# A change to a kernel

A Trainium2 kernel in raw Bass. Each change is traced through the code before it is run; then its result is given, and at the end why.

## The inputs

From the reference program:

~~~python
D_MODEL = 1024
BATCH = 1
SEQ = 256
DEPTH = 2
CHUNK = 64
N_A_LAYERS = DEPTH // 2
N_B_LAYERS = DEPTH - N_A_LAYERS
HEAD_DIM = 64
MIX_WIDTH = D_MODEL
MEM_HEADS = 4
MEM_WIDTH = MEM_HEADS * HEAD_DIM
MIXER_WIDTH = MIX_WIDTH - MEM_WIDTH
POOL_WINDOWS = (2, 4, 8, 16)
POOL_GROUPS = len(POOL_WINDOWS)
POOL_GROUP_WIDTH = MIXER_WIDTH // POOL_GROUPS
ATTN_HEADS = MIXER_WIDTH // HEAD_DIM
KV_HEADS = 4
GQA_GROUP = ATTN_HEADS // KV_HEADS
WINDOW = 128
WINDOW_CHUNKS = WINDOW // CHUNK
ROT_DIM = HEAD_DIM // 4
ROPE_THETA = 500000.0
D_FF = ((8 * D_MODEL // 3 + 127) // 128) * 128
N_MEM = 256
EPS = 1e-6
NEG_INF = -1e30
kernel_name = 'hybrid_pool_swa_sink_yoco_encoder'
_drawn_inputs = setup_inputs
def setup_inputs(seed: int = 0) -> dict:
    key = jax.random.key(seed)
    ks = jax.random.split(key, 26)
    def nrm(k, shape, fan_in):
        return jax.random.normal(k, shape, jnp.float32) * (fan_in ** -0.5)
    def gain(k, shape):
        return 1.0 + 0.05 * jax.random.normal(k, shape, jnp.float32)
    start = jax.random.randint(ks[2], (BATCH, 1), 0, 4096, dtype=jnp.int32) * CHUNK
    positions = (start + jnp.arange(SEQ, dtype=jnp.int32)[None, :]).astype(jnp.int32)
    return {
        'x': jax.random.normal(ks[0], (BATCH, SEQ, D_MODEL), jnp.float32),
        'mem': jax.random.normal(ks[1], (BATCH, N_MEM, D_MODEL), jnp.float32),
        'positions': positions,
        'ffn1_norm': gain(ks[3], (DEPTH, D_MODEL)),
        'ffn1_w_gate_up': nrm(ks[4], (DEPTH, D_MODEL, 2 * D_FF), D_MODEL),
        'ffn1_w_down': nrm(ks[5], (DEPTH, D_FF, D_MODEL), D_FF),
        'mix_norm': gain(ks[6], (DEPTH, D_MODEL)),
        'w_in': nrm(ks[7], (DEPTH, D_MODEL, MIX_WIDTH), D_MODEL),
        'w_out': nrm(ks[8], (DEPTH, MIX_WIDTH, D_MODEL), MIX_WIDTH),
        'pool_w': nrm(ks[9], (N_A_LAYERS, POOL_GROUPS, POOL_GROUP_WIDTH, POOL_GROUP_WIDTH), POOL_GROUP_WIDTH),
        'pool_scale': gain(ks[10], (N_A_LAYERS, MIXER_WIDTH)),
        'attn_q_norm': gain(ks[11], (N_B_LAYERS, HEAD_DIM)),
        'attn_sinks': 0.5 * jax.random.normal(ks[12], (N_B_LAYERS, ATTN_HEADS), jnp.float32),
        'kv_norm': gain(ks[13], (D_MODEL,)),
        'w_kv': nrm(ks[14], (D_MODEL, 2 * KV_HEADS * HEAD_DIM), D_MODEL),
        'k_norm': gain(ks[15], (HEAD_DIM,)),
        'mem_norm': gain(ks[16], (DEPTH, D_MODEL)),
        'w_mem_kv': nrm(ks[17], (DEPTH, D_MODEL, 2 * MEM_WIDTH), D_MODEL),
        'mem_q_norm': gain(ks[18], (DEPTH, HEAD_DIM)),
        'mem_k_norm': gain(ks[19], (DEPTH, HEAD_DIM)),
        'ffn2_norm': gain(ks[20], (DEPTH, D_MODEL)),
        'ffn2_w_gate_up': nrm(ks[21], (DEPTH, D_MODEL, 2 * D_FF), D_MODEL),
        'ffn2_w_down': nrm(ks[22], (DEPTH, D_FF, D_MODEL), D_FF),
    }
def setup_inputs(seed=0):
    import zlib
    import numpy as np
    out = dict(_drawn_inputs(seed))
    spreads = {}
    factors = {'attn_q_norm': 8.0,
     'attn_sinks': 8.0,
     'kv_norm': 7.912,
     'k_norm': 8.0,
     'mem_norm': 8.0,
     'mem_q_norm': 8.0,
     'mem_k_norm': 8.0}
    for name, (base, spread) in spreads.items():
        noise = np.random.default_rng([zlib.crc32(name.encode()), seed]).standard_normal(out[name].shape)
        drawn = base * np.exp(spread * noise) if base else spread * noise
        out[name] = __import__('jax').numpy.asarray(drawn.astype(out[name].dtype))
    for name, factor in factors.items():
        out[name] = (out[name] * factor).astype(out[name].dtype)
    return out
~~~

## The kernel

This version passes the check below. Parts that the changes do not touch are left out, as marked.

~~~python
from contextlib import ExitStack
import numpy as np
import concourse.bass as bass
from concourse import mybir
F32 = mybir.dt.float32
F32R = mybir.dt.float32r
I32 = mybir.dt.int32
ALU = mybir.AluOpType
ACT = mybir.ActivationFunctionType
AX = mybir.AxisListType
P = 128
D = 1024
S = 256
NT = S // P
KC = D // P
FF = ((8 * D // 3 + 127) // 128) * 128
FB = 256
STEPS = FF // FB
# ... lines 19 to 26 left out
GC = GW // 2
# ... lines 28 to 31 left out
EPS = 1e-6
# ... lines 33 to 44 stand in the diff
    return float(a), float(b), float(2 * np.pi - a - b)
STAGES = [("ffn0", 0), ("mkv0", 2), ("z0b", 2), ("z0a", 2), ("out0", 4), ("ffn1", 0), ("kv", 2),
          ("ffn2", 0), ("z1a", 2), ("mkv1", 2), ("z1b", 2), ("out1", 4), ("ffn3", 0)]
COLUMN_HALF = {"mkv0": 0, "mkv1": 0, "kv": 0, "z0a": 0, "z0b": 1, "z1a": 0, "z1b": 1}
def weight_slots():
    used = [0] * SLOTS
    base = 0
    units = {}
# ... lines 53 to 70 left out
UNIT = weight_slots()
# ... lines 72 to 75 left out
FOLLOWING = {name: after for (name, _), (after, _) in zip(STAGES, STAGES[1:] + [(None, 0)])}
GAIN_ROWS = [("ffn1_norm", 0, 2), ("mem_norm", 2, 2), ("mix_norm", 4, 2), ("ffn2_norm", 6, 2), ("kv_norm", 8, 1)]
GAINS = 9
FIRST_GAINS = 2
# ... lines 80 to 90 left out
HEADTS = [("mq0", 7, 1), ("mk0", 6, 0), ("k1", 6, 2), ("mk1", 1, 3)]
QUERIES = [(0, 0), (0, 1), (1, 0), (1, 1)]
QUERY_BANK = (6, 7, 1, 3)
ROUNDS = [("mem", 0, 0, MEMH, 2 * P), ("mem", 1, 0, MEMH, 2 * P),
          ("band", 0, 0, 8, P), ("band", 1, 0, 8, P), ("band", 0, 8, 4, P), ("mem", 0, 0, MEMH, 2 * P),
          ("band", 1, 8, 4, P), ("mem", 1, 0, MEMH, 2 * P)]
# ... lines 97 to 103 stand in the diff
def shape_constants():
    ident = np.eye(P, dtype=np.float32)
# ... lines 106 to 123 left out
def encoder_kernel(nc, a, out):
    with ExitStack() as ctx:
        def sb(name, shape, dt=F32):
            return ctx.enter_context(nc.sbuf_tensor(name, shape, dt))
        def sem(name):
            return ctx.enter_context(nc.semaphore(name))
        ps = ctx.enter_context(nc.psum_tensor("ps", [P, 8, 512], F32))
        w_raw = [sb(f"w_raw{s}", [P, 4, 512]) for s in range(SLOTS)]
        w_hi = [sb(f"w_hi{s}", [P, 4, 512], F32R) for s in range(SLOTS)]
        w_lo = [sb(f"w_lo{s}", [P, 4, 512], F32R) for s in range(SLOTS)]
        h = sb("h", [P, NT, D])
# ... lines 135 to 144 stand in the diff
        endT_lo = sb("endT_lo", [P, 2, NT, P], F32R)
        kv_sb = sb("kv_sb", [P, NT, 512])
# ... lines 147 to 155 left out
        qT = shared[:, 0:8 * S].rearrange("p (n t) -> p n t", n=8)
        probs = sb("probs", [P, 2, SOFT])
# ... lines 158 to 163 stand in the diff
        v_mixed = sb("v_mixed", [P, KVH * HD])
# ... lines 165 to 187 left out
        gain_col = sb("gain_col", [P, GAINS * KC])
# ... lines 189 to 192 left out
        gains_landed = [sem(f"gains_landed{g}") for g in range(2)]
        gains_turned = sem("gains_turned")
        gains_ready = sem("gains_ready")
# ... lines 196 to 200 left out
        first_x_lo = [sem(f"first_x_lo{t}") for t in range(NT)]
# ... lines 202 to 205 left out
        lo_ready = [sem(f"lo_ready{s}") for s in range(SLOTS)]
        weights_used = [sem(f"weights_used{s}") for s in range(SLOTS)]
        row_summed = sem("row_summed")
        row_scaled = sem("row_scaled")
# ... lines 210 to 212 left out
        split_lo = [[sem(f"split_lo{t}{b}") for b in range(2)] for t in range(NT)]
# ... lines 214 to 220 stand in the diff
        h_ready = [[sem(f"h_ready{t}{b}") for b in range(2)] for t in range(NT)]
        mkv_done = sem("mkv_done")
        mkv_ready = sem("mkv_ready")
        kv_done = sem("kv_done")
        kv_ready = sem("kv_ready")
# ... lines 226 to 258 left out
        def product_done(eng, t, first_done, count, unit):
            if t == 0:
                eng.wait_ge(first_done, count)
            else:
                all_used(eng, unit)
# ... lines 264 to 278 left out
        def split_no(name):
            return SPLITS.index(name) + 1
# ... lines 281 to 294 left out
        def row_scale(name, t):
            c = SUMS.index(name) * NT + t
            return row_rs[:, c:c + 1]
        def row_scaled_no(name, t):
            return SUMS.index(name) * NT + t + 1
# ... lines 300 to 305 left out
            return QUERIES.index((n, t)) + 1
# ... lines 307 to 313 stand in the diff
            kind, t, h0, nh, width = ROUNDS[r]
            return [(w * (nh // 2) + q, w, q, 2 * q + w) for w in range(2) for q in range(nh // 2)]
        def score_view(r):
            kind, t, h0, nh, width = ROUNDS[r]
            bank = ROUND_BANK[r]
# ... lines 319 to 512 left out
        def _(act):
# ... lines 514 to 550 left out
            def split(name, t, b):
                if name in SCALES:
                    act.wait_ge(scaled[t][b], scale_no(name, t, b))
                    src = scaled_view(t, b)
                else:
                    act.wait_ge(turned[t][b], turn_no(name))
# ... lines 557 to 576 stand in the diff
                    first_x_hi[0] if part == 0 else split_hi[0][0], 1)
            def split_gained(part):
                if part == 0:
                    act.wait_ge(first_turned[1], 1)
                else:
                    act.wait_ge(turned[1][0], turn_no("H0"))
                for kk in range(2):
                    k = 2 * part + kk
                    ins = nc.scalar.activation(tr_hi["main"][:, k, P:S], first_turned_view(1, part)[:, kk, :], ACT.Copy,
                                               scale=first_gain(k))
                ins.then_inc(first_x_hi[1] if part == 0 else split_hi[1][0], 1)
            def ffn(f, norm, after, behind=None):
# ... lines 589 to 637 stand in the diff
                    split(into, 0, 0)
                    row_sum(after, 0)
# ... lines 640 to 643 left out
            def head_copy(y):
                name, bank, g = HEADTS[y]
# ... lines 646 to 697 left out
            act.dma_start(ident[:, :], a["c_ident"]).then_inc(ident_landed, 16)
            act.dma_start(gain_rows[0], a["ffn1_norm"].rearrange("l (k p) -> (l k) p", p=P)).then_inc(gains_landed[0], 16)
            act.wait_ge(ones_ready, 1)
            nc.scalar.activation(table_scratch[:, :], table_scratch[:, :], ACT.Silu)
# ... lines 702 to 719 stand in the diff
# ... lines 720 to 765 left out
            split("H45", 0, 0)
            split("H45", 0, 1)
# ... lines 768 to 773 stand in the diff
# ... lines 774 to 807 left out
        def _(dve):
# ... lines 809 to 827 left out
            def low_first(k):
                s, _ = UNIT["ffn0", k // 4]
                if k % 2:
                    dve.wait_ge(hi_ready[s], k % 4 // 2 + 1)
                else:
                    dve.wait_ge(first_hi, k // 2 + 1)
                nc.vector.tensor_tensor(w_lo[s][:, k % 4, :], w_raw[s][:, k % 4, :], w_hi[s][:, k % 4, :].bitcast(F32),
                                        ALU.subtract).then_inc(lo_ready[s] if k % 2 else first_lo, 1)
            def low_unit(name, m, halves=(0, 1)):
                low(name, UNIT[name, m], unit_part(name, m)[1], halves)
            def scale(name, t, b):
                g = SPLIT_GAIN[name] * KC + 4 * b
                dve.wait_ge(turned[t][b], turn_no(name))
                if name == "H45":
                    dve.wait_ge(split_lo[t][b], split_no("K45"))
                    dve.wait_ge(split_hi[t][b], split_no("K45"))
                nc.vector.tensor_tensor(scaled_view(t, b), turned_view(name, t, b),
                                        gain_col[:, g:g + 4].unsqueeze(2).to_broadcast([P, 4, P]),
                                        ALU.mult).then_inc(scaled[t][b], 1)
            def split(name, t, b):
                dest = SPLIT_INTO.get(name, "main")
                hi = tr_hi[dest][:, 4 * b:4 * b + 4, t * P:(t + 1) * P]
                lo = tr_lo[dest][:, 4 * b:4 * b + 4, t * P:(t + 1) * P]
                dve.wait_ge(split_hi[t][b], split_no(name))
                nc.vector.tensor_tensor(lo, scaled_view(t, b) if name in SCALES else turned_view(name, t, b),
                                        hi.bitcast(F32), ALU.subtract).then_inc(split_lo[t][b], 1)
# ... lines 854 to 867 left out
                nc.vector.tensor_tensor(tr_lo["main"][:, first_half(part), 0:P], scaled_view(0, 0)[:, first_half(part), :],
                                        tr_hi["main"][:, first_half(part), 0:P].bitcast(F32), ALU.subtract).then_inc(
                    first_x_lo[0] if part == 0 else split_lo[0][0], 1)
            def split_gained(part):
                if part == 0:
                    dve.wait_ge(first_x_hi[1], 1)
                else:
                    dve.wait_ge(split_hi[1][0], split_no("H0"))
                for kk in range(2):
                    k = 2 * part + kk
                    ins = nc.vector.scalar_tensor_tensor(
                        out=tr_lo["main"][:, k, P:S], in0=first_turned_view(1, part)[:, kk, :], scalar=first_gain(k),
                        in1=tr_hi["main"][:, k, P:S].bitcast(F32), op0=ALU.mult, op1=ALU.subtract)
                ins.then_inc(first_x_lo[1] if part == 0 else split_lo[1][0], 1)
# ... lines 882 to 903 stand in the diff
            def ffn(f, norm, after, behind=None):
                name = f"ffn{f}"
# ... lines 906 to 965 stand in the diff
                split(into, 1, 0)
                split(into, 1, 1)
            def kv_copy(dst, done, ready, base, name, norm, bank, t):
                product_done(dve, t, done, base // NT + 1, UNIT[name, 1])
                dve.wait_ge(row_scaled, row_scaled_no(norm, t))
                nc.vector.tensor_scalar(dst[:, t, :], ps[:, bank + t, :], row_scale(norm, t), None,
                                        ALU.mult).then_inc(ready, 1)
# ... lines 973 to 1074 left out
            def output(r):
# ... lines 1076 to 1078 left out
                nc.vector.tensor_tensor(
# ... lines 1080 to 1082 left out
                    ALU.mult).then_inc(o_ready, 1)
            def split_out(name, l, after):
                r = SUM_STAGES.index(f"out{l}")
# ... lines 1086 to 1113 stand in the diff
            split_first(1)
# ... lines 1115 to 1125 stand in the diff
            def pool_output(t):
                for g in range(GROUPS):
                    dve.wait_ge(pool_y_done, t + 1)
                    nc.vector.scalar_tensor_tensor(
# ... lines 1130 to 1132 left out
                        op0=ALU.mult, op1=ALU.mult).then_inc(pool_y_ready, 1)
# ... lines 1134 to 1158 left out
            split("Y0", 1, 1)
            low_unit("out0", 2)
# ... lines 1161 to 1179 stand in the diff
                nc.vector.tensor_copy(v_mixed[CHUNK:P, :], kv_sb[CHUNK:P, 0, 256:512]).then_inc(mixed_ready, 1)
# ... lines 1181 to 1235 left out
        def _(pe):
# ... lines 1237 to 1241 left out
            def turn_first(t, part):
                pe.wait_ge(first_x_landed[t] if part == 0 else x_landed[t][0], 16)
                for kk in range(2):
                    k = 2 * part + kk
                    mm = pe.transpose(first_turned_view(t, part)[:, kk, :], h[:, t, k * P:(k + 1) * P], ident[:, :])
                mm.then_inc(first_turned[t] if part == 0 else turned[t][0], 1)
            def turn_h(name, t, b):
                if name == "H0":
                    pe.wait_ge(x_landed[t][b], 16)
                else:
                    pe.wait_ge(h_ready[t][b], STEP_OF[name])
                turn(name, h, t, b)
# ... lines 1254 to 1296 stand in the diff
                pe.matmul(dst, x_hi, wl, start=False, stop=False)
                return pe.matmul(dst, x_lo, wh, start=False, stop=stop)
            def product(units, turn, t, dst, src, split_name, wait_src, hook=None, chunks=range(KC)):
                for k in chunks:
                    s, c = units[k // 4]
                    kk = k % 4
                    if hook is not None:
                        hook(k)
                    if wait_src and kk == 0:
                        pe.wait_ge(split_lo[t][k // 4], split_no(split_name))
                    if t == 0 and kk % 2 == 0:
                        pe.wait_ge(lo_ready[s], (c + turn) * 2 + (kk // 2 + 1))
# ... lines 1309 to 1313 left out
            def projection(name, src, split_name, bank, done, t, hook=None):
                mm = product((UNIT[name, 0], UNIT[name, 1]), 0, t, ps[:, bank, :], src, split_name, True, hook)
                if t == 0:
                    mm.then_inc(done, 1)
            def late_tile(name):
                def hook(k):
                    if k == 2:
                        turn_h(name, 1, 0)
                    elif k == 4:
                        turn_h(name, 1, 1)
                return hook
            def ffn(f, norm, after, first_hook=None):
# ... lines 1326 to 1344 stand in the diff
                        pe.wait_ge(actT_lo_ready, c0 + c + 1)
                    pe.wait_ge(lo_ready[s], (used + c) * 2 + (fc + 1))
                    for t in range(NT):
                        xh, xl = actT_hi[:, fc, t, :], actT_lo[:, fc, t, :]
                        wh = [w_hi[s][:, 2 * fc + n, :] for n in range(2)]
                        wl = [w_lo[s][:, 2 * fc + n, :] for n in range(2)]
# ... lines 1351 to 1358 left out
                def end_bank(t, n):
                    s, used = UNIT[name, "end"]
                    for fc in range(2):
                        if (t, n) == (0, 0):
                            pe.wait_ge(lo_ready[s], used * 2 + (fc + 1))
                        mm = three(ps[:, SUM_BANK + 2 * t + n, :], endT_hi[:, fc, t, :], endT_lo[:, fc, t, :],
                                   w_hi[s][:, 2 * fc + n, :], w_lo[s][:, 2 * fc + n, :], False, fc == 1)
                        if (t, n) == (1, 1):
                            mm.then_inc(weights_used[s], 1)
                    if (t, n) != (1, 1):
                        mm.then_inc(sum_done, 1)
# ... lines 1370 to 1410 stand in the diff
                end_bank(0, 1)
                if after is None:
# ... lines 1413 to 1516 left out
            def out_ends(l, after, first=None, second=None):
# ... lines 1518 to 1527 left out
                out_part(l, 1, 0, 1, third)
# ... lines 1529 to 1535 stand in the diff
            def keep_warm(n):
                for _ in range(n):
# ... lines 1538 to 1540 left out
            pe.wait_ge(gains_landed[0], 16)
# ... lines 1542 to 1549 stand in the diff
            z0b = ("z0b", "main", "H2")
# ... lines 1551 to 1586 left out
            pe.wait_ge(split_lo[0][1], split_no("Y0"))
            out_part(0, 0, 1, 0)
            out_part(0, 1, 0, 0)
            pe.wait_ge(split_lo[1][1], split_no("Y0"))
# ... lines 1591 to 1598 stand in the diff
                if k == 6:
# ... lines 1600 to 1708 left out
~~~

## The check

Each version is built for the chip and then run in the instruction-level simulator with its race detector on. The run must end, and the outputs must be finite and agree with the reference within bounds. A version can fail by a data race, a semaphore race, a deadlock, NaN or inf, wrong values, a read of memory that it has not written, or a refusal by the build. The simulator fills memory that was never written with NaN and refuses most reads of bytes that still belong to an earlier tile.

## Change 1, to the kernel above

~~~diff
--- before.py
+++ after.py
@@ -33,12 +33,14 @@
 NEG_INF = -1e30
 SM_SCALE = HD ** -0.5
 SLOTS = 3
-WARM_PRODUCTS = (7, 3)
+WARM_PRODUCTS = (7, 4)
 MAGIC = 1.5 * 2.0 ** 23
 SUM_BANK = 0
 GU_BANK = 4
 TR_BANK = 6
-FIRST_BANKS = ((SUM_BANK, TR_BANK + 1), (SUM_BANK + 2, SUM_BANK + 3))
+FIRST_BANKS = ((SUM_BANK, SUM_BANK + 1), (SUM_BANK + 2, SUM_BANK + 3))
+RS_BANK = SUM_BANK + 1
+KV_BANK = GU_BANK + 2
 def two_pi_parts():
     a = np.floor(2 * np.pi * 2 ** 9) / 2 ** 9
     b = np.floor((2 * np.pi - a) * 2 ** 22) / 2 ** 22
@@ -97,7 +99,7 @@
 LAYER_ROUNDS = [(0, 2), (2, 8)]
 Z_ORDER = [(0, 1), (0, 0), (1, 0), (1, 1)]
 ROUND_BANK = (6, 4, 4, 6, 4, 6, 4, 6)
-Y_BANK = {("Y0", 0, 0): 0, ("Y0", 0, 1): 1, ("Y0", 1, 0): 2, ("Y0", 1, 1): 3,
+TURN_BANK = {("H0", 0, 1): 0, ("H0", 1, 1): 2, ("Y0", 0, 0): 0, ("Y0", 0, 1): 1, ("Y0", 1, 0): 2, ("Y0", 1, 1): 3,
           ("Y1", 0, 0): 0, ("Y1", 0, 1): 3, ("Y1", 1, 0): 2, ("Y1", 1, 1): 7}
 SMALL_LOADS = 23
 SOFT = 1024
@@ -135,10 +137,12 @@
         z = sb("z", [P, NT, D])
         ycat = sb("ycat", [P, NT, D])
         twice_keys = ycat[:, :, 0:KVH * 2 * HD].rearrange("p t (n w d) -> p t n w d", n=KVH, w=2)
-        tr_hi = {n: sb(f"{n}T_hi", [P, KC, S], F32R) for n in ("main", "side", "y")}
-        tr_lo = {n: sb(f"{n}T_lo", [P, KC, S], F32R) for n in ("main", "side", "y")}
-        silu_g = sb("silu_g", [P, NT, FB])
-        act_f = sb("act_f", [P, NT, FB])
+        both = sb("mainT", [P, KC, 2, S], F32R)
+        tr_hi = {n: sb(f"{n}T_hi", [P, KC, S], F32R) for n in ("side", "y")}
+        tr_lo = {n: sb(f"{n}T_lo", [P, KC, S], F32R) for n in ("side", "y")}
+        tr_hi["main"], tr_lo["main"] = both[:, :, 0, :], both[:, :, 1, :]
+        gate_up_f = sb("gate_up_f", [P, 2, 2, S])
+        silu_g, act_f = gate_up_f[:, 0, :, :], gate_up_f[:, 1, :, :]
         actT_hi = sb("actT_hi", [P, 2, NT, P], F32R)
         actT_lo = sb("actT_lo", [P, 2, NT, P], F32R)
         endT_hi = sb("endT_hi", [P, 2, NT, P], F32R)
@@ -158,6 +162,7 @@
         pT = sb("pT", [P, 2, SOFT])
         gain_rows = [pT[0:FIRST_GAINS * KC, 0, 0:P], pT[0:(GAINS - FIRST_GAINS) * KC, 0, P:2 * P]]
         squares = probs[:, 1, :]
+        rs_rows = pT[:, 1, 0:S]
         pooledT = [kv_sb[0:GC, :, :].rearrange("p t n -> p (t n)").rearrange("p (c t) -> p c t", c=8),
                    kT[0:GC, :, :].rearrange("p h t -> p (h t)").rearrange("p (c t) -> p c t", c=8)]
         ident = sb("ident", [P, P])
@@ -214,7 +219,12 @@
         gu_done = sem("gu_done")
         silu_ready = sem("silu_ready")
         act_ready = sem("act_ready")
-        act_turned = sem("act_turned")
+        parts_copied = sem("parts_copied")
+        gate_summed = sem("gate_summed")
+        up_summed = sem("up_summed")
+        gate_ready = sem("gate_ready")
+        rs_turned = sem("rs_turned")
+        rs_ready = sem("rs_ready")
         actT_hi_ready = sem("actT_hi_ready")
         actT_lo_ready = sem("actT_lo_ready")
         sum_done = sem("sum_done")
@@ -307,7 +317,7 @@
         def head_no(name):
             return HEADSUMS.index(name) + 1
         def turn_bank(name, t, b):
-            return TR_BANK + 1 if name == "M" else Y_BANK.get((name, t, b), SUM_BANK + 2 * t + b)
+            return TURN_BANK.get((name, t, b), SUM_BANK + 2 * t + b)
         def turned_view(name, t, b):
             return ps[:, turn_bank(name, t, b), :].rearrange("p (k t) -> p k t", k=4)
         def slots(r):
@@ -557,20 +567,29 @@
                     src = turned_view(name, t, b)
                 nc.scalar.copy(tr_hi[SPLIT_INTO.get(name, "main")][:, 4 * b:4 * b + 4, t * P:(t + 1) * P],
                                src).then_inc(split_hi[t][b], 1)
-            def silu(f, c, t, norm):
-                s, used = UNIT[f"ffn{f}", "gate"][1]
-                if t == 0:
+            def parts(f, c, fb):
+                if fb == 0:
                     act.wait_ge(gu_done, f * STEPS + c + 1)
                 else:
+                    s, used = UNIT[f"ffn{f}", "gate"][1]
                     act.wait_ge(weights_used[s], (used + c) * 2 + 2)
-                if isinstance(c, int) and c == 0:
-                    act.wait_ge(row_scaled, row_scaled_no(norm, t))
-                nc.scalar.activation(silu_g[:, t, :], ps[:, GU_BANK + t, 0:FB], ACT.Silu,
-                                     scale=row_scale(norm, t)).then_inc(silu_ready, 1)
-            def actT_high(e):
-                act.wait_ge(act_turned, e + 1)
+                if not isinstance(c, int) or c > 0:
+                    act.wait_ge(actT_lo_ready, f * STEPS + c)
+                nc.scalar.copy(gate_up_f[:, :, fb, :],
+                               ps[:, GU_BANK + 2 * fb:GU_BANK + 2 * fb + 2, S:2 * S]).then_inc(parts_copied, 1)
+            def silu(f, c, fb):
+                act.wait_ge(gate_ready, (f * STEPS + c) * 2 + (fb + 1))
+                nc.scalar.activation(silu_g[:, fb, :], silu_g[:, fb, :], ACT.Silu).then_inc(silu_ready, 1)
+            def scale_rows(f):
+                act.wait_ge(rs_turned, f + 1)
+                nc.scalar.copy(rs_rows, ps[:, RS_BANK, 0:S]).then_inc(rs_ready, 1)
+            def actT_high(f, c):
+                s, used = UNIT[f"ffn{f}", "down"]
+                act.wait_ge(act_ready, (f * STEPS + c) * 2 + 2)
+                if not isinstance(c, int) or c > 0:
+                    act.wait_ge(weights_used[s], (used + c) * 2)
                 nc.scalar.copy(actT_hi[:, :, :, :].rearrange("p c t n -> p (c t n)"),
-                               ps[:, TR_BANK, :]).then_inc(actT_hi_ready, 1)
+                               act_f[:, :, :].rearrange("p c n -> p (c n)")).then_inc(actT_hi_ready, 1)
             def split_first(part):
                 act.wait_ge(first_scaled, part + 1)
                 nc.scalar.copy(tr_hi["main"][:, first_half(part), 0:P], scaled_view(0, 0)[:, first_half(part), :]).then_inc(
@@ -589,49 +608,62 @@
                 name = f"ffn{f}"
                 gate = UNIT[name, "gate"]
                 e0 = f * STEPS
-                def step(c, first=False, mem=False):
-                    if not first:
-                        high(name, UNIT[name, "down"], None, turn=c - 1)
-                    if first and f == 0:
-                        high(name, gate[0], 0, (0,), turn=c + 1)
-                    silu(f, c, 0, norm)
-                    if first and f == 0:
-                        high(name, gate[0], 0, (1,), turn=c + 1)
-                    if not first:
-                        actT_high(e0 + c - 1)
+                def first_step():
+                    if f == 0:
+                        high(name, gate[0], 0, (0,), turn=1)
+                    scale_rows(f)
+                    if f == 0:
+                        act.wait_ge(gains_turned, 2)
+                        nc.scalar.copy(gain_col[:, FIRST_GAINS * KC:GAINS * KC],
+                                       ps[:, RS_BANK, S:S + (GAINS - FIRST_GAINS) * KC]).then_inc(gains_ready, 1)
+                    parts(f, 0, 0)
+                    silu(f, 0, 0)
+                    high(name, gate[0], 0, (1,) if f == 0 else (0, 1), turn=1)
+                    high(name, gate[1], 1, (0,), turn=1)
+                    if f == 0:
+                        parts(f, 0, 1)
+                        silu(f, 0, 1)
+                    high(name, gate[1], 1, (1,), turn=1)
+                    if f > 0:
+                        parts(f, 0, 1)
+                        silu(f, 0, 1)
+                def step(c, mem=False):
+                    actT_high(f, c - 1)
+                    high(name, UNIT[name, "down"], None, turn=c - 1)
+                    parts(f, c, 0)
+                    silu(f, c, 0)
                     if mem:
                         split("M", 0, 0)
-                    if not first or f > 0:
-                        high(name, gate[0], 0, turn=c + 1)
-                    silu(f, c, 1, norm)
+                        split("M", 0, 1)
+                    high(name, gate[0], 0, turn=c + 1)
                     if mem:
-                        split("M", 0, 1)
-                    high(name, gate[1], 1, turn=c + 1)
-                    if mem:
-                        act.wait_ge(gains_turned, 2)
-                        nc.scalar.copy(gain_col[:, FIRST_GAINS * KC:GAINS * KC],
-                                       ps[:, TR_BANK, 0:(GAINS - FIRST_GAINS) * KC]).then_inc(gains_ready, 1)
                         split("M", 1, 0)
                         split("M", 1, 1)
+                    high(name, gate[1], 1, turn=c + 1)
+                    parts(f, c, 1)
+                    silu(f, c, 1)
+                    if mem:
                         row_sum("M", 0)
                         row_sum("M", 1)
-                step(0, first=True)
+                first_step()
                 step(1, mem=f == 0)
                 if behind is not None:
                     behind()
                 with act.Fori(2, STEPS - 1) as i:
                     step(i)
                 last = STEPS - 1
+                actT_high(f, last - 1)
                 high(name, UNIT[name, "down"], None, turn=last - 1)
-                silu(f, last, 0, norm)
-                actT_high(e0 + last - 1)
+                parts(f, last, 0)
+                silu(f, last, 0)
                 high(name, UNIT[name, "end"], None)
-                silu(f, last, 1, norm)
                 if FOLLOWING[name] is not None:
                     high_unit(FOLLOWING[name], 0)
-                act.wait_ge(act_turned, e0 + last + 1)
+                parts(f, last, 1)
+                silu(f, last, 1)
+                act.wait_ge(act_ready, (e0 + last) * 2 + 2)
                 nc.scalar.copy(endT_hi[:, :, :, :].rearrange("p c t n -> p (c t n)"),
-                               ps[:, TR_BANK + 1, :]).then_inc(actT_hi_ready, 1)
+                               act_f[:, :, :].rearrange("p c n -> p (c n)")).then_inc(actT_hi_ready, 1)
                 if FOLLOWING[name] is not None:
                     high_unit(FOLLOWING[name], 1)
                     into = "K45" if after == "H45" else after
@@ -702,18 +734,18 @@
             act.wait_ge(gains_turned, 1)
             nc.scalar.copy(gain_col[:, 0:FIRST_GAINS * KC], ps[:, TR_BANK, 0:FIRST_GAINS * KC]).then_inc(gains_ready, 1)
             high_first(0)
+            split_gained(0)
             split_first(0)
-            split_gained(0)
             high_first(1)
             split_gained(1)
             split_first(1)
             high_first(2)
             high_first(3)
+            split("H0", 0, 1)
             high_first(4)
-            split("H0", 0, 1)
-            row_sum("H0", 0)
             high_first(5)
             split("H0", 1, 1)
+            row_sum("H0", 0)
             high_first(6)
             high_first(7)
             row_sum("H0", 1)
@@ -768,6 +800,11 @@
             high_unit("ffn2", 1)
             split("H45", 1, 0)
             split("H45", 1, 1)
+            for t in range(NT):
+                product_done(act, t, kv_done, 1, UNIT["kv", 1])
+                act.wait_ge(row_scaled, row_scaled_no("H45", t))
+                nc.scalar.activation(kv_sb[:, t, :], ps[:, KV_BANK + t, :], ACT.Copy,
+                                     scale=row_scale("H45", t)).then_inc(kv_ready, 1)
             ffn(2, "H45", "H7")
             high_unit("mkv1", 0)
             head_copy(2)
@@ -882,22 +919,35 @@
             def scaled_split(name, t, b):
                 scale(name, t, b)
                 split(name, t, b)
-            def gated(f, c, t, norm, turned_before):
-                dve.wait_ge(silu_ready, (f * STEPS + c) * 2 + (t + 1))
-                if turned_before is not None:
-                    dve.wait_ge(act_turned, turned_before)
+            def sums(f, c, fb):
+                bank = GU_BANK + 2 * fb
+                n = (f * STEPS + c) * 2 + (fb + 1)
+                dve.wait_ge(parts_copied, n)
+                nc.vector.tensor_tensor(silu_g[:, fb, :], ps[:, bank, 0:S], silu_g[:, fb, :],
+                                        ALU.add).then_inc(gate_summed, 1)
+                nc.vector.tensor_tensor(act_f[:, fb, :], ps[:, bank + 1, 0:S], act_f[:, fb, :],
+                                        ALU.add).then_inc(up_summed, 1)
                 if isinstance(c, int) and c == 0:
+                    dve.wait_ge(rs_ready, f + 1)
+                dve.wait_ge(gate_summed, n)
+                nc.vector.tensor_tensor(silu_g[:, fb, :], silu_g[:, fb, :], rs_rows, ALU.mult).then_inc(gate_ready, 1)
+            def gated(f, c, fb):
+                dve.wait_ge(silu_ready, (f * STEPS + c) * 2 + (fb + 1))
+                nc.vector.scalar_tensor_tensor(out=act_f[:, fb, :], in0=act_f[:, fb, :], scalar=0.5,
+                                               in1=silu_g[:, fb, :], op0=ALU.mult, op1=ALU.mult).then_inc(act_ready, 1)
+            def act_low(dst, e):
+                dve.wait_ge(actT_hi_ready, e + 1)
+                hi = actT_hi if dst is actT_lo else endT_hi
+                nc.vector.tensor_tensor(dst[:, :, :, :].rearrange("p c t n -> p (c t n)"),
+                                        act_f[:, :, :].rearrange("p c n -> p (c n)"),
+                                        hi[:, :, :, :].rearrange("p c t n -> p (c t n)").bitcast(F32),
+                                        ALU.subtract).then_inc(actT_lo_ready, 1)
+            def residual(r, norm, t, b):
+                sum_of(dve, r, t, b)
+                weight = 1.0
+                if norm is not None:
                     dve.wait_ge(row_scaled, row_scaled_no(norm, t))
-                nc.vector.scalar_tensor_tensor(out=act_f[:, t, :], in0=ps[:, GU_BANK + t, FB:2 * FB],
-                                               scalar=row_scale(norm, t), in1=silu_g[:, t, :],
-                                               op0=ALU.mult, op1=ALU.mult).then_inc(act_ready, 1)
-            def actT_low(e):
-                dve.wait_ge(actT_hi_ready, e + 1)
-                nc.vector.tensor_tensor(actT_lo[:, :, :, :].rearrange("p c t n -> p (c t n)"), ps[:, TR_BANK, :],
-                                        actT_hi[:, :, :, :].rearrange("p c t n -> p (c t n)").bitcast(F32),
-                                        ALU.subtract).then_inc(actT_lo_ready, 1)
-            def residual(r, weight, t, b):
-                sum_of(dve, r, t, b)
+                    weight = row_scale(norm, t)
                 part = h[:, t, b * 512:(b + 1) * 512]
                 nc.vector.scalar_tensor_tensor(out=part, in0=ps[:, SUM_BANK + 2 * t + b, :], scalar=weight, in1=part,
                                                op0=ALU.mult, op1=ALU.add).then_inc(h_ready[t][b], 1)
@@ -906,60 +956,74 @@
                 gate = UNIT[name, "gate"]
                 r = SUM_STAGES.index(name)
                 e0 = f * STEPS
-                def step(c, first=False, mem=False):
-                    if not first:
-                        low(name, UNIT[name, "down"], None, turn=c - 1)
-                    if first and f == 0:
-                        low(name, gate[0], 0, (0,), turn=c + 1)
-                    gated(f, c, 0, norm, None if first else e0 + c)
-                    if first and f == 0:
-                        low(name, gate[0], 0, (1,), turn=c + 1)
-                    if not first:
-                        actT_low(e0 + c - 1)
+                def first_step():
+                    if f == 0:
+                        low(name, gate[0], 0, (0,), turn=1)
+                    sums(f, 0, 0)
+                    if f == 0:
+                        low(name, gate[0], 0, (1,), turn=1)
+                    gated(f, 0, 0)
+                    if f == 0:
+                        sums(f, 0, 1)
+                        low(name, gate[1], 1, (0,), turn=1)
+                        gated(f, 0, 1)
+                        low(name, gate[1], 1, (1,), turn=1)
+                    else:
+                        low(name, gate[0], 0, turn=1)
+                        low(name, gate[1], 1, (0,), turn=1)
+                        sums(f, 0, 1)
+                        low(name, gate[1], 1, (1,), turn=1)
+                        gated(f, 0, 1)
+                def step(c, mem=False):
+                    act_low(actT_lo, e0 + c - 1)
+                    low(name, UNIT[name, "down"], None, turn=c - 1)
+                    sums(f, c, 0)
+                    gated(f, c, 0)
                     if mem:
                         split("M", 0, 0)
-                    if not first or f > 0:
-                        low(name, gate[0], 0, turn=c + 1)
-                    gated(f, c, 1, norm, None)
-                    if mem:
                         split("M", 0, 1)
-                    low(name, gate[1], 1, turn=c + 1)
+                    low(name, gate[0], 0, turn=c + 1)
                     if mem:
                         split("M", 1, 0)
                         split("M", 1, 1)
-                step(0, first=True)
+                    low(name, gate[1], 1, (0,), turn=c + 1)
+                    sums(f, c, 1)
+                    low(name, gate[1], 1, (1,), turn=c + 1)
+                    gated(f, c, 1)
+                first_step()
                 step(1, mem=f == 0)
                 if behind is not None:
                     behind()
                 with dve.Fori(2, STEPS - 1) as i:
                     step(i)
                 last = STEPS - 1
+                act_low(actT_lo, e0 + last - 1)
                 low(name, UNIT[name, "down"], None, turn=last - 1)
-                gated(f, last, 0, norm, e0 + last)
-                actT_low(e0 + last - 1)
+                sums(f, last, 0)
+                gated(f, last, 0)
                 low(name, UNIT[name, "end"], None)
-                gated(f, last, 1, norm, None)
-                if FOLLOWING[name] is not None:
-                    low_unit(FOLLOWING[name], 0)
-                dve.wait_ge(actT_hi_ready, e0 + last + 1)
-                nc.vector.tensor_tensor(endT_lo[:, :, :, :].rearrange("p c t n -> p (c t n)"), ps[:, TR_BANK + 1, :],
-                                        endT_hi[:, :, :, :].rearrange("p c t n -> p (c t n)").bitcast(F32),
-                                        ALU.subtract).then_inc(actT_lo_ready, 1)
+                sums(f, last, 1)
+                if after is not None:
+                    low_unit(FOLLOWING[name], 0, (0,))
+                gated(f, last, 1)
+                if after is not None:
+                    low_unit(FOLLOWING[name], 0, (1,))
+                act_low(endT_lo, e0 + last)
                 if after is None:
                     for t in range(NT):
-                        residual(r, 0.5, t, 0)
-                        residual(r, 0.5, t, 1)
+                        residual(r, norm, t, 0)
+                        residual(r, norm, t, 1)
                     return
                 into = "K45" if after == "H45" else after
                 low_unit(FOLLOWING[name], 1, (0,))
-                residual(r, 0.5, 0, 0)
-                residual(r, 0.5, 0, 1)
+                residual(r, norm, 0, 0)
+                residual(r, norm, 0, 1)
                 scale(into, 0, 0)
                 split(into, 0, 0)
                 low_unit(FOLLOWING[name], 1, (1,))
-                residual(r, 0.5, 1, 0)
+                residual(r, norm, 1, 0)
                 scale(into, 0, 1)
-                residual(r, 0.5, 1, 1)
+                residual(r, norm, 1, 1)
                 split(into, 0, 1)
                 scale(into, 1, 0)
                 scale(into, 1, 1)
@@ -1086,28 +1150,29 @@
                 low_unit(name, 0, (0,))
                 if l == 1:
                     probs_copy(7)
-                residual(r, 1.0, 0, 0)
+                residual(r, None, 0, 0)
                 if l == 1:
                     output(7)
                 low_unit(name, 0, (1,))
                 if l == 1:
                     split("Y1", 1, 1)
-                residual(r, 1.0, 0, 1)
+                residual(r, None, 0, 1)
                 scaled_split(after, 0, 0)
                 scale(after, 0, 1)
-                residual(r, 1.0, 1, 0)
+                residual(r, None, 1, 0)
+                low_unit(name, 1, (0,))
+                scale(after, 1, 0)
+                residual(r, None, 1, 1)
+                split(after, 1, 0)
+                scale(after, 1, 1)
                 split(after, 0, 1)
-                low_unit(name, 1, (0,))
-                residual(r, 1.0, 1, 1)
-                scale(after, 1, 0)
+                split(after, 1, 1)
                 low_unit(name, 1, (1,))
-                split(after, 1, 0)
-                scaled_split(after, 1, 1)
             dve.wait_ge(gains_ready, 1)
             scale_first(0)
             low_first(0)
+            split_gained(0)
             split_first(0)
-            split_gained(0)
             low_first(1)
             scale_first(1)
             split_gained(1)
@@ -1115,11 +1180,11 @@
             low_first(2)
             low_first(3)
             scale("H0", 0, 1)
-            low_first(4)
             split("H0", 0, 1)
             scale("H0", 1, 1)
+            low_first(4)
+            split("H0", 1, 1)
             low_first(5)
-            split("H0", 1, 1)
             low_first(6)
             low_first(7)
             ffn(0, "H0", "H2")
@@ -1161,19 +1226,18 @@
             low_unit("out0", 3)
             split_out("ffn1", 0, "H3")
             ffn(1, "H3", "H45", rope_tables)
-            low_unit("ffn2", 0)
-            kv = (kv_sb, kv_done, kv_ready, 0, "kv", "H45", GU_BANK)
-            kv_copy(*kv, 0)
             scale("H45", 0, 0)
             scale("H45", 0, 1)
+            low_unit("ffn2", 0, (0,))
             split("H45", 0, 0)
             split("H45", 0, 1)
-            kv_copy(*kv, 1)
-            low_unit("ffn2", 1)
             scale("H45", 1, 0)
+            low_unit("ffn2", 0, (1,))
+            split("H45", 1, 0)
             scale("H45", 1, 1)
-            split("H45", 1, 0)
+            low_unit("ffn2", 1, (0,))
             split("H45", 1, 1)
+            low_unit("ffn2", 1, (1,))
             def keys():
                 dve.wait_ge(kv_ready, NT)
                 nc.vector.tensor_copy(v_mixed[0:CHUNK, :], kv_sb[0:CHUNK, 1, 256:512]).then_inc(mixed_ready, 1)
@@ -1254,43 +1318,62 @@
             def turn_mem(t, b):
                 if (t, b) == (0, 0):
                     pe.wait_ge(mem_landed, 16)
-                else:
-                    last = 2 * t + b - 1
-                    pe.wait_ge(split_lo[last // 2][last % 2], split_no("M"))
+                elif (t, b) == (0, 1):
+                    pe.wait_ge(rs_ready, 1)
+                    pe.wait_ge(gains_ready, 2)
                 turn("M", ycat, t, b)
-            def first_piece(k, t):
+            def turn_scales(f, norm):
+                pe.wait_ge(row_scaled, row_scaled_no(norm, NT - 1))
+                for t in range(NT):
+                    mm = pe.transpose(ps[:, RS_BANK, t * P:(t + 1) * P], row_scale(norm, t).to_broadcast([P, P]), ident[:, :])
+                mm.then_inc(rs_turned, 1)
+            def gate_products(units, k, fb, tile, start, stop):
+                s, _ = units[k // 4]
+                tokens = slice(0, S) if tile is None else slice(tile * P, (tile + 1) * P)
+                for j in range(2):
+                    dst = ps[:, GU_BANK + 2 * fb + j, :].rearrange("p (c t) -> p c t", c=2)
+                    cols = slice(j * FB + fb * P, j * FB + (fb + 1) * P)
+                    wh, wl = w_hi[s][:, k % 4, cols], w_lo[s][:, k % 4, cols]
+                    if not stop:
+                        pe.matmul(dst[:, :, tokens], wh, both[:, k, :, tokens], start=start, stop=False)
+                    mm = pe.matmul(dst[:, 0, tokens], wl, both[:, k, 0, tokens], start=False, stop=False)
+                    if stop:
+                        mm = pe.matmul(dst[:, :, tokens], wh, both[:, k, :, tokens], start=False, stop=True)
+                return mm
+            def first_piece(k, fb):
                 s, _ = UNIT["ffn0", k // 4]
-                kk = k % 4
-                if k == 0:
-                    pe.wait_ge(first_x_lo[t], 1)
-                elif k in (2, 4):
-                    pe.wait_ge(split_lo[t][k // 4], split_no("H0"))
-                if t == 0:
+                if fb == 0:
+                    for t in range(NT):
+                        if k == 0:
+                            pe.wait_ge(first_x_lo[t], 1)
+                        elif k in (2, 4):
+                            pe.wait_ge(split_lo[t][k // 4], split_no("H0"))
                     if k % 2:
-                        pe.wait_ge(lo_ready[s], kk // 2 + 1)
+                        pe.wait_ge(lo_ready[s], k % 4 // 2 + 1)
                     else:
                         pe.wait_ge(first_lo, k // 2 + 1)
-                mm = three(ps[:, GU_BANK + t, :], tr_hi["main"][:, k, t * P:(t + 1) * P], tr_lo["main"][:, k, t * P:(t + 1) * P],
-                           w_hi[s][:, kk, :], w_lo[s][:, kk, :], k == 0, k == KC - 1)
-                if t == 1 and kk % 2 == 1:
+                mm = gate_products(UNIT["ffn0", "gate"], k, fb, None, k == 0, k == KC - 1)
+                if fb == 1 and k % 2 == 1:
                     mm.then_inc(weights_used[s], 1)
-                if t == 0 and k == KC - 1:
+                if fb == 0 and k == KC - 1:
                     mm.then_inc(gu_done, 1)
             def first_step():
-                first_piece(0, 0)
                 turn_first(0, 1)
                 turn_first(1, 1)
-                first_piece(0, 1)
-                first_piece(1, 0)
-                first_piece(1, 1)
-                turn_h("H0", 0, 1)
-                first_piece(2, 0)
-                first_piece(2, 1)
-                turn_h("H0", 1, 1)
-                first_piece(3, 0)
-                for k in range(4, KC):
+                for k in range(KC - 2):
                     first_piece(k, 0)
-                    first_piece(k - 1, 1)
+                    first_piece(k, 1)
+                    if k == 1:
+                        turn_h("H0", 0, 1)
+                    elif k == 2:
+                        turn_h("H0", 1, 1)
+                first_piece(KC - 2, 0)
+                turn_scales(0, "H0")
+                pe.wait_ge(gains_landed[1], 16 * (len(GAIN_ROWS) - 1))
+                pe.transpose(ps[:, RS_BANK, S:S + (GAINS - FIRST_GAINS) * KC], gain_rows[1],
+                             ident[0:(GAINS - FIRST_GAINS) * KC, 0:(GAINS - FIRST_GAINS) * KC]).then_inc(gains_turned, 1)
+                first_piece(KC - 1, 0)
+                first_piece(KC - 2, 1)
                 first_piece(KC - 1, 1)
             def three(dst, x_hi, x_lo, wh, wl, start, stop):
                 pe.matmul(dst, x_hi, wh, start=start, stop=False)
@@ -1326,19 +1409,38 @@
                 name = f"ffn{f}"
                 gate = UNIT[name, "gate"]
                 c0 = f * STEPS
-                def gate_up(c, t, first=False, hook=None):
-                    if not first or f > 0:
-                        pe.wait_ge(act_ready, (c0 + c) * 2 + (t - 1))
-                    mm = product(gate, c, t, ps[:, GU_BANK + t, :], "main", norm, first, hook)
-                    if t == 0:
+                def gate_up(c, fb, hook=None):
+                    if not isinstance(c, int) or c > 0:
+                        pe.wait_ge(up_summed, (c0 + c) * 2 + (fb - 1))
+                    for k in range(KC):
+                        s, used = gate[k // 4]
+                        if hook is not None:
+                            hook(k)
+                        if fb == 0 and k % 2 == 0:
+                            pe.wait_ge(lo_ready[s], (used + c) * 2 + (k % 4 // 2 + 1))
+                        mm = gate_products(gate, k, fb, None, k == 0, k == KC - 1)
+                        if fb == 1 and k % 2 == 1:
+                            mm.then_inc(weights_used[s], 1)
+                    if fb == 0:
                         mm.then_inc(gu_done, 1)
-                def turn_act(c, bank):
-                    pe.wait_ge(act_ready, (c0 + c) * 2 + 2)
-                    for fc in range(2):
-                        for t in range(NT):
-                            mm = pe.transpose(ps[:, bank, (fc * NT + t) * P:(fc * NT + t + 1) * P],
-                                              act_f[:, t, fc * P:(fc + 1) * P], ident[:, :])
-                    mm.then_inc(act_turned, 1)
+                def first_gate_up(hook):
+                    for t in range(NT):
+                        pe.wait_ge(split_lo[t][0], split_no(norm))
+                        for k in range(KC // 2):
+                            s, used = gate[0]
+                            if t == 0 and k % 2 == 0:
+                                pe.wait_ge(lo_ready[s], used * 2 + (k // 2 + 1))
+                            if t == 0 and hook is not None:
+                                hook(k)
+                            gate_products(gate, k, 0, t, k == 0, False)
+                    for t in range(NT):
+                        pe.wait_ge(split_lo[t][1], split_no(norm))
+                    for k in range(KC // 2, KC):
+                        s, used = gate[1]
+                        if k % 2 == 0:
+                            pe.wait_ge(lo_ready[s], used * 2 + (k % 4 // 2 + 1))
+                        mm = gate_products(gate, k, 0, None, False, k == KC - 1)
+                    mm.then_inc(gu_done, 1)
                 def down(c, fc, first=False):
                     s, used = UNIT[name, "down"]
                     if fc == 0:
@@ -1370,41 +1472,35 @@
                 if f == 0:
                     first_step()
                 else:
-                    if name == "ffn2":
-                        pe.wait_ge(kv_ready, 1)
-                    gate_up(0, 0, first=True, hook=first_hook)
+                    first_gate_up(first_hook)
                     if name == "ffn2":
                         pe.wait_ge(kv_ready, NT)
-                    gate_up(0, 1, first=True)
+                    turn_scales(f, norm)
+                    gate_up(0, 1)
+                def memory_turns(k):
+                    if k == 4:
+                        turn_mem(1, 0)
+                        turn_mem(1, 1)
                 gate_up(1, 0)
-                turn_act(0, TR_BANK)
                 if f == 0:
                     turn_mem(0, 0)
-                gate_up(1, 1)
+                    turn_mem(0, 1)
+                gate_up(1, 1, memory_turns if f == 0 else None)
                 if f == 0:
-                    turn_mem(0, 1)
+                    for t in range(NT):
+                        for b in range(2):
+                            pe.wait_ge(split_lo[t][b], split_no("M"))
                 down(0, 0, first=True)
-                if f == 0:
-                    turn_mem(1, 0)
-                    pe.wait_ge(gains_landed[1], 16 * (len(GAIN_ROWS) - 1))
-                    pe.transpose(ps[:, TR_BANK, 0:(GAINS - FIRST_GAINS) * KC], gain_rows[1],
-                                 ident[0:(GAINS - FIRST_GAINS) * KC, 0:(GAINS - FIRST_GAINS) * KC]).then_inc(gains_turned, 1)
                 down(0, 1)
-                if f == 0:
-                    turn_mem(1, 1)
-                    pe.wait_ge(gains_ready, 2)
                 last = STEPS - 1
                 with pe.Fori(2, last) as i:
                     gate_up(i, 0)
-                    turn_act(i - 1, TR_BANK)
                     gate_up(i, 1)
                     down(i - 1, 0)
                     down(i - 1, 1)
                 gate_up(last, 0)
-                turn_act(last - 1, TR_BANK)
                 gate_up(last, 1)
                 down(last - 1, 0)
-                turn_act(last, TR_BANK + 1)
                 down(last - 1, 1)
                 pe.wait_ge(actT_lo_ready, c0 + last + 1)
                 end_bank(0, 0)
@@ -1529,7 +1625,7 @@
                 out_part(l, 1, 1, 1, fourth)
             def end_tile(name):
                 def hook(k):
-                    if k == 4:
+                    if k == 3:
                         turn_h(name, 1, 1)
                 return hook
             pe.wait_ge(warm_ready, 1)
@@ -1542,8 +1638,8 @@
             pe.transpose(ps[:, TR_BANK, 0:FIRST_GAINS * KC], gain_rows[0],
                          ident[0:FIRST_GAINS * KC, 0:FIRST_GAINS * KC]).then_inc(gains_turned, 1)
             turn_first(0, 0)
+            turn_first(1, 0)
             keep_warm(WARM_PRODUCTS[1])
-            turn_first(1, 0)
             ffn(0, "H0", "H2")
             projection("mkv0", "side", "M", GU_BANK, mkv_done, 0, late_tile("H2"))
             projection("mkv0", "side", "M", GU_BANK + 1, mkv_done, 1)
@@ -1591,8 +1687,8 @@
             out_part(0, 1, 1, 0)
             out_ends(0, "H3")
             ffn(1, "H3", "H45", end_tile("H3"))
-            projection("kv", "y", "K45", GU_BANK, kv_done, 0, late_tile("H45"))
-            projection("kv", "y", "K45", GU_BANK + 1, kv_done, 1)
+            projection("kv", "y", "K45", KV_BANK, kv_done, 0, late_tile("H45"))
+            projection("kv", "y", "K45", KV_BANK + 1, kv_done, 1)
             ffn(2, "H45", "H7")
             def late_and_keys(k):
                 late_tile("H7")(k)
~~~

### Trace

1. The hunks in order.
- Constants: `FIRST_BANKS` becomes ((0,1),(2,3)), `RS_BANK` is 1, `KV_BANK` is 6, and `TURN_BANK` sends M to banks 0..3.
- Buffers: `both` packs main hi and lo, `gate_up_f` packs `silu_g` and `act_f`, and `rs_rows` is `pT[:, 1, 0:S]`.
- Semaphores: `parts_copied`, `gate_summed`, `up_summed`, `gate_ready`, `rs_turned` and `rs_ready` replace `act_turned`.
- ACT: `parts`, `silu`, `scale_rows`, `actT_high`, a new step order, and the kv copy.
- DVE: `sums`, `gated`, `act_low`, `residual` with a row scale, and reordered splits.
- PE: `turn_scales`, `gate_products`, `first_piece`, `first_gate_up`, M turns without split waits, kv into banks 6 and 7, and `end_tile` at k=3.

2. Arithmetic of the transposed gate. `dst` is bank 4+2·fb+j, split into c=0 (columns 0..255) and c=1 (256..511). `wh` times hi and lo fills both halves, and `wl` times hi adds to c=0. `parts` copies columns 256..511 of banks 4,5 (fb 0) or 6,7 (fb 1) into `gate_up_f[:, :, fb, :]`, shape [P,2,256]. `sums` adds columns 0..255. Gate goes to `silu_g` and up to `act_f`, which agrees with j. The up factor's row scale moves to `residual`, and the 0.5 moves into `gated`. The algebra holds.

3. Does the PE overwrite banks 4..7 too early? `pe.wait_ge(up_summed, (c0 + c) * 2 + (fb - 1))` at c=1 needs 1 for fb 0 and 2 for fb 1. At c=2 it needs 3 and 4. The up sum follows the gate sum on the DVE, and both follow `parts_copied`, so both readers of the pair are finished.

4. Is `act_f` overwritten while still read? `parts(f, c, fb)` waits for `actT_lo_ready` at f·STEPS+c, the count after `act_low` of step c-1. `actT_high(f, c)` waits for `(used + c) * 2`: for c=1 that is one completed down turn, the last reader of `actT_hi`. The end goes to `endT_hi`. `gated` reads `act_f` through `silu_ready`, which follows `gate_ready`, from a DVE instruction issued after the up sum. The VectorE queue is strict FIFO, so that DVE instruction's increment covers the up sum too. These close.

5. Could ffn0's first step deadlock? PE runs both blocks for k=0..5, then (6,0), then waits for row_scaled of H0 tile 1. ACT reaches `row_sum("H0", 1)` after `high_first(7)`, which needs no later PE work in the printed lines. ACT then waits for `rs_turned` 1 and `gains_turned` 2, both issued before `first_piece(7,0)`. `parts(0,0,1)` needs `weights_used` from `first_piece(7,1)`, issued without waiting on that ACT copy. No cycle appears.

6. M turns. Bank 0 held H0 (0,1), and PE waited for `split_lo[0][1]` at k=4. Bank 1 waits for `rs_ready` 1 and `gains_ready` 2. Banks 2 and 3 held tile 1 of H0, whose splits are waited. Before `down(0, 0, first=True)`, all four `split_lo` waits for M appear. Closed.

7. Bank 1 in ffn0: `turn_scales` increments `rs_turned` on its second transpose. PE then waits only for `gains_landed[1]`, a DMA count, and transposes the gains into bank 1 columns 256..311. ACT may at that time copy columns 0..255 of bank 1 after `rs_turned`. Does a line order them? None of the printed PE lines waits for `rs_ready` before the gains transpose. The bytes are disjoint; the Trainium skill's PSUM page calls a TensorE write beside a ScalarE read in one bank and quadrant a collision. This is a possible bank conflict, depending on how the detector treats disjoint bytes.

8. kv and ffn2. kv fills banks 6 and 7, and ACT copies them once `kv_done` is 1 and row_scaled has come. `first_gate_up` uses banks 4 and 5 only, and PE waits for `kv_ready` NT before `gate_up(0, 1)` writes 6 and 7. ACT performs the copies before `ffn(2, ...)`. Closed.

9. `first_gate_up` for f=1,2,3. The call is `gate_products(gate, k, 0, t, k == 0, False)` inside `for t`. Trace bank 4:
- t=0, k=0: `start=True`, writing columns 0..127 and 256..383. Then k=1..3 add there.
- t=1, k=0: `start=True` again in the same bank 4, writing columns 128..255 and 384..511. Then k=1..3 add.
- k=4: `tile` is None and `start=False` over all 512 columns.

10. Does the second start harm tile 0? Its data are untouched. The PSUM page of the Trainium skill says that a first-matmul flag clears the written-bits of the whole 2 KiB bank on the quadrants written, not only the addressed columns. The output has 128 partitions, so all quadrants are cleared. After t=1, columns 0..127 and 256..383 hold the k=0..3 sums with their bits clear.

11. At k=4, `pe.matmul(dst[:, :, tokens], wh, both[:, k, :, tokens], start=start, stop=False)` meets clear bits in tile 0's columns and overwrites. For those tokens, gate and up of fb 0 then sum only k=4..7: half the contraction of 1024 is lost. Tile 1's bits are set, so its sum is right. Bank 5 goes the same way.

12. Does another line restore it? Between the t loops and the k=4 loop stand only `split_lo` and `lo_ready` waits; the hook at k=3 turns into another bank. The fb 1 block uses `gate_up(0, 1)` with `tile` None and one start, and ffn0 uses one start per bank through `first_piece`. The fault touches step 0, fb 0, tile 0 of ffn1, ffn2 and ffn3.

13. Size: 128 of the FF hidden units, for 128 tokens, get half-sums in three feed-forward blocks. FF is 2816, so about 4.5 percent of the hidden units are substantially wrong. The values stay finite, and an error of that size should exceed a close bound.

14. Weighing: the bank 1 overlap of step 7 would come earlier but is on disjoint bytes. The second start in step 9 acts on every schedule. The forecast is finite but wrong outputs, with a bank conflict as the second possibility.

Verdict before the run: it gives wrong values (chance of passing: 13 in 100).

### Result

The version failed with a data race.

~~~text
RaceCondition: Single-core race (core 0)
READ(gain_col) without proper synchronization with prior op WRITE(gain_col) which is Activation instruction #4, but this READ is only synchronized with Activation instructions through #0.
Prior Instruction I-877 : ACT TensorCopy wait:S[gains_turned]>=1 out=[dt.float32@gain_col_set:[[72, 128], [1, 16]]] in=[dt.float32@ps_set+3072:[[4096, 128], [1, 16]]]  update:S[gains_ready]++1
Current Instruction I-881 : ACT Activation wait:S[first_turned1]>=1 out=[dt.float32r@mainT_set+128:[[4096, 128], [1, 128]]] in=[dt.float32@ps_set+1024:[[4096, 128], [1, 128]], 0, dt.float32@gain_col_set:[[72, 128], [1, 1]], 0] func=ActivationFunctionType.Copy 
~~~

## Trying a fix

The message names a write of `gain_col` columns 0..15 by ACT #4 (I-877) and a read by ACT I-881, which waits only for `first_turned1` and is ordered with ACT through #0. I-881 is `split_gained(0)`. Before the change `split_first(0)` stood first; its `first_scaled` wait followed the DVE's `gains_ready` wait and so covered the write. The swap removed that cover. `split_gained` needs its own wait for `gains_ready` 1, which keeps the new order. The DVE waits for it already. Steps 9 to 11 hold and hide behind the race: tile 1's start in `first_gate_up` clears tile 0's written-bits, so only the bank's first product may start. Step 7 holds too: the gains transpose may write bank 1 beside ACT's copy, and placing it before `turn_scales` orders them.

~~~diff
--- before.py
+++ after.py
@@ -597,4 +597,5 @@
             def split_gained(part):
                 if part == 0:
+                    act.wait_ge(gains_ready, 1)
                     act.wait_ge(first_turned[1], 1)
                 else:
@@ -1369,8 +1370,8 @@
                         turn_h("H0", 1, 1)
                 first_piece(KC - 2, 0)
-                turn_scales(0, "H0")
                 pe.wait_ge(gains_landed[1], 16 * (len(GAIN_ROWS) - 1))
                 pe.transpose(ps[:, RS_BANK, S:S + (GAINS - FIRST_GAINS) * KC], gain_rows[1],
                              ident[0:(GAINS - FIRST_GAINS) * KC, 0:(GAINS - FIRST_GAINS) * KC]).then_inc(gains_turned, 1)
+                turn_scales(0, "H0")
                 first_piece(KC - 1, 0)
                 first_piece(KC - 2, 1)
@@ -1433,5 +1434,5 @@
                             if t == 0 and hook is not None:
                                 hook(k)
-                            gate_products(gate, k, 0, t, k == 0, False)
+                            gate_products(gate, k, 0, t, t == 0 and k == 0, False)
                     for t in range(NT):
                         pe.wait_ge(split_lo[t][1], split_no(norm))
~~~

ACT's own increment of `gains_ready` precedes the new wait, so it cannot block, and the second increment comes later on ACT. With one start per bank, tile 1's first products meet clear bits and overwrite, and k=4 adds to both tiles. The moved transpose waits only for a DMA. The remaining risk is another fault behind the race, in the many reordered hand-offs or in left-out lines. Chance of passing: 66 in 100.

The patched version passed the check.

The run confirms that the message is gone and that the check passes; the patched version was not run on a chip. The wait cures the ordering fault; the start and transpose hunks had no run alone. That `first_scaled` follows `gains_ready` rests on the left-out body of `scale_first`. "Waits only for a DMA" is loose: `16 * (len(GAIN_ROWS) - 1)` counts four loads. Restoring `split_first(0)` first would undo a reorder.

## Why change 1 failed

The rule that decides is the message's: program order on ACT does not order a read after an earlier ACT write. Before the change the wait `act.wait_ge(first_scaled, part + 1)` of `split_first(0)` did: that version passed the detector, and the swap took only this wait from in front of the read. The increment that it waits for stands in code left out.

The start in `first_gate_up` has its own rule, from the PSUM page of the Trainium skill: a first-matmul flag clears the bits of the whole bank on the quadrants written.

Chip harm of the scale read is unclear. The skill's VectorE page reports stale same-engine scalar reads, a ScalarE accumulator output used as `scale` among them; here `high_first(0)`, body left out, stands between.

The trace in hindsight. No step checked the head of the ACT startup hunk: step 1 folded it into "a new step order", and step 5 took up only the hunk's end, `row_sum("H0", 1)`. Listing the waits of `split_first(0)` and `split_gained(0)` would have shown that the second reads `first_gain(k)` with no wait of its own that leads back to the copy. ACT's own queue order was left unquestioned.

Step 8 is loose: only tile 0 of kv waits on `kv_done`; `product_done` sends tile 1 to `all_used`. Step 1 is loose too: `TURN_BANK` has no entry for M, and it is the default in `turn_bank` that sends M to banks 0..3.

Steps 9 to 11 agree with the code and the PSUM page, and step 7's overlap is real by that page. The failing run stopped earlier and shows neither, and the patched version changed both along with the wait, so its pass proves neither. Step 14 ranked only these two.

To carry over. When a change reorders calls on one engine, list the waits each moved call stood behind and check whether one of them, directly or through another engine, carried the completion of an earlier access that the moved call depends on, one on the same engine included.
